# A change to a kernel

A Trainium2 kernel in raw Bass. Each change is traced through the code before it is run; then its result is given, and at the end why.

## The inputs

From the reference program:

~~~python
D_MODEL = 1024
BATCH = 1
SEQ = 2048
DEPTH = 2
N_MIXERS = 2
RMS_EPS = 1e-6
GLA_HEADS = 4
GLA_DK = D_MODEL // 2
GLA_DV = D_MODEL
GLA_DK_HEAD = GLA_DK // GLA_HEADS
GLA_DV_HEAD = GLA_DV // GLA_HEADS
GLA_GATE_RANK = 16
GLA_GATE_TEMP = 16.0
GLA_CHUNK = 64
GLA_IN_COLS = 2 * GLA_DK + 2 * GLA_DV + GLA_GATE_RANK
LRU_WIDTH = D_MODEL
LRU_BLOCKS = 4
LRU_BLOCK_W = LRU_WIDTH // LRU_BLOCKS
LRU_CONV_W = 4
LRU_C = 8.0
MOE_GROUPS = 4
MOE_EXPERTS_PER_GROUP = 8
MOE_EXPERTS = MOE_GROUPS * MOE_EXPERTS_PER_GROUP
MOE_TOPK = 2
MOE_FF = D_MODEL // 4
MOE_BLOCK = 128
N_GLA_LAYERS = (DEPTH + 1) // 2
N_LRU_LAYERS = DEPTH // 2
kernel_name = "hybrid_gla_rglru_hier_moe"
_drawn_inputs = setup_inputs
def setup_inputs(seed: int = 0) -> dict:
    key = jax.random.key(seed)
    ks = jax.random.split(key, 32)
    f32 = jnp.float32
    def nrm(k, shape, fan_in):
        return jax.random.normal(k, shape, f32) * (fan_in ** -0.5)
    def gain(k, shape):
        return 1.0 + 0.02 * jax.random.normal(k, shape, f32)
    def small(k, shape, s=0.02):
        return s * jax.random.normal(k, shape, f32)
    ng, nl, L = N_GLA_LAYERS, N_LRU_LAYERS, DEPTH
    u = jax.random.uniform(ks[18], (nl, LRU_WIDTH), f32, minval=0.9, maxval=0.999)
    s = u ** (1.0 / LRU_C)
    lam = jnp.log(s) - jnp.log1p(-s)
    return {
        "x": jax.random.normal(ks[0], (BATCH, SEQ, D_MODEL), f32),
        "gla_norm": gain(ks[1], (ng, D_MODEL)),
        "gla_w_in": nrm(ks[2], (ng, D_MODEL, GLA_IN_COLS), D_MODEL),
        "gla_w_alpha": nrm(ks[3], (ng, GLA_GATE_RANK, GLA_DK), GLA_GATE_RANK),
        "gla_b_alpha": small(ks[4], (ng, GLA_DK), 0.1),
        "gla_head_norm": gain(ks[5], (ng, GLA_DV_HEAD)),
        "gla_w_out": nrm(ks[6], (ng, GLA_DV, D_MODEL), GLA_DV),
        "lru_norm": gain(ks[7], (nl, D_MODEL)),
        "lru_w_in": nrm(ks[8], (nl, D_MODEL, 2 * LRU_WIDTH), D_MODEL),
        "lru_conv_w": nrm(ks[9], (nl, LRU_CONV_W, LRU_WIDTH), LRU_CONV_W),
        "lru_conv_b": small(ks[10], (nl, LRU_WIDTH)),
        "lru_w_rgate": nrm(ks[11], (nl, LRU_BLOCKS, LRU_BLOCK_W, LRU_BLOCK_W), LRU_BLOCK_W),
        "lru_b_rgate": small(ks[12], (nl, LRU_WIDTH)),
        "lru_w_igate": nrm(ks[13], (nl, LRU_BLOCKS, LRU_BLOCK_W, LRU_BLOCK_W), LRU_BLOCK_W),
        "lru_b_igate": small(ks[14], (nl, LRU_WIDTH)),
        "lru_lambda": lam,
        "lru_w_out": nrm(ks[15], (nl, LRU_WIDTH, D_MODEL), LRU_WIDTH),
        "moe_norm": gain(ks[16], (L, D_MODEL)),
        "moe_w_group": nrm(ks[17], (L, D_MODEL, MOE_GROUPS), D_MODEL),
        "moe_w_expert": nrm(ks[19], (L, D_MODEL, MOE_EXPERTS), D_MODEL),
        "moe_w_gate": nrm(ks[20], (L, MOE_EXPERTS, D_MODEL, MOE_FF), D_MODEL),
        "moe_w_up": nrm(ks[21], (L, MOE_EXPERTS, D_MODEL, MOE_FF), D_MODEL),
        "moe_w_down": nrm(ks[22], (L, MOE_EXPERTS, MOE_FF, D_MODEL), MOE_FF),
        "final_norm": gain(ks[23], (D_MODEL,)),
    }
def setup_inputs(seed=0):
    import zlib
    import numpy as np
    out = dict(_drawn_inputs(seed))
    spreads = {}
    factors = {'lru_norm': 3.126, 'lru_b_rgate': 8.0, 'lru_b_igate': 6.071, 'final_norm': 2.905}
    for name, (base, spread) in spreads.items():
        noise = np.random.default_rng([zlib.crc32(name.encode()), seed]).standard_normal(out[name].shape)
        drawn = base * np.exp(spread * noise) if base else spread * noise
        out[name] = jnp.asarray(drawn.astype(out[name].dtype))
    for name, factor in factors.items():
        out[name] = (out[name] * factor).astype(out[name].dtype)
    return out
~~~

## The kernel

This version passes the check below. Parts that the changes do not touch are left out, as marked.

~~~python
import math
from contextlib import ExitStack
import concourse.bass as bass
from concourse import mybir
from concourse.alu_op_type import AluOpType as ALU
ACT = mybir.ActivationFunctionType
AX = mybir.AxisListType
F32 = mybir.dt.float32
F32R = mybir.dt.float32r
BF16 = mybir.dt.bfloat16
I32 = mybir.dt.int32
U32 = mybir.dt.uint32
P = 128
BANK = 512
START = 4
DMA = 16
T = 2048
D = 1024
KD = D // P
NT = T // P
EPS = 1e-6
HALVES = 2
TH = T // HALVES
# ... lines 24 to 31 left out
CHUNK = 64
NC = GROUP // CHUNK
GATE_TEMP = 16.0
LRU_BLOCKS = 4
LBW = 256
LCT = LBW // P
TAPS = 4
LRU_STEPS = 33
LRU_C = 8.0
GROUPS = 4
EPG = 8
E = GROUPS * EPG
FF = 256
# ... lines 45 to 50 stand in the diff
    return k * DMA + DMA
def nth_store(k):
    return k * DMA + DMA * (START + 1)
class Steps:
    def __init__(self, eng, sem):
        self.eng, self.sem, self.base, self.n = eng, sem, 0, 0
    def __call__(self, ins):
        self.add(ins)
        self.wait()
    def add(self, ins):
        ins.then_inc(self.sem, 1)
        self.n += 1
    def wait(self):
        self.eng.wait_ge(self.sem, self.base + self.n)
    def loop(self, done):
        self.base, self.n = done, 0
    def after(self, done):
        self.base, self.n = done, 0
def matmul3(nc, out, w_hi, w_lo, x_hi, x_lo, first, last):
    nc.tensor.matmul(out, w_hi, x_hi, start=first, stop=False)
    nc.tensor.matmul(out, w_hi, x_lo, start=False, stop=False)
    return nc.tensor.matmul(out, w_lo, x_hi, start=False, stop=last)
class Memory:
# ... lines 74 to 76 left out
    def sb(self, name, shape, dt=F32):
        return self.ctx.enter_context(self.nc.sbuf_tensor(f"{self.stage}_{name}", shape, dt))
    def ps(self, name, shape, dt=F32):
        return self.ctx.enter_context(self.nc.psum_tensor(f"{self.stage}_{name}", shape, dt))
    def plain(self, name):
        s = self.nc.alloc_semaphore(name=f"{self.stage}_{name}")
        self.held.append(s)
        return s
    def sem(self, name):
        s = self.plain(name)
        self.primed.append(s)
        return s
    def store(self, name):
        s = self.plain(name)
# ... lines 91 to 104 left out
def stand(eng):
    eng.nop(nofuse=True)
class Consts:
    def __init__(self, nc, ctx):
        def sb(name, shape, dt=F32):
            return ctx.enter_context(nc.sbuf_tensor(name, shape, dt))
        self.ident = sb("ident", [P, P])
        self.causal = sb("causal", [P, P])
        self.keep = sb("keep", [P, GROUP])
        self.before = sb("before", [P, P], BF16)
        self.ones_bf = sb("ones_bf", [P, P], BF16)
        self.ones_row = sb("ones_row", [P, E])
# ... lines 117 to 124 stand in the diff
        block = ctx.enter_context(nc.Block())
        @block.gpsimd
        def _(pool):
            done = Steps(pool, made)
            done.add(pool.memset(k.ident[:], 0.0))
            done.add(pool.memset(k.causal[:], 1.0))
            done.add(pool.memset(k.keep[:], 1.0))
            done.add(pool.memset(k.before[:], 1.0))
# ... lines 133 to 138 stand in the diff
            done.wait()
            done.add(pool.affine_select(out=k.ident[:], in_=k.ident[:], compare_op=ALU.not_equal,
                                        fill=1.0, base=0, pattern=[[-1, P]], channel_multiplier=1))
            done.add(pool.affine_select(out=k.causal[:], in_=k.causal[:], compare_op=ALU.is_ge,
                                        fill=0.0, base=0, pattern=[[1, P]], channel_multiplier=-1))
            done.add(pool.affine_select(out=k.before[:], in_=k.before[:], compare_op=ALU.is_gt,
                                        fill=0.0, base=0, pattern=[[1, P]], channel_multiplier=-1))
            chunk_starts = k.keep[:].rearrange("p (c t) -> p c t", t=CHUNK)[:, :, 0]
            done.add(pool.memset(chunk_starts, 0.0))
            done.wait()
            done(pool.memset(k.causal[0:CHUNK, CHUNK:P], 0.0))
class Norm:
    def __init__(self, m, k, x, h, square, depth=2):
# ... lines 152 to 156 left out
        self.norm_w_in = m.plain("norm_w_in")
# ... lines 158 to 168 left out
    def vector(self, nc, dve, step, j, t):
        dve.wait_ge(self.std_done, nth(t))
        step(nc.vector.reciprocal(self.rstd[:, j:j + 1], self.std[:, j:j + 1]))
        nc.vector.scalar_tensor_tensor(out=self.h[:, j], in0=self.x[:, j], scalar=self.rstd[:, j:j + 1],
                                       in1=self.norm_w[:], op0=ALU.mult, op1=ALU.mult)\
            .then_inc(self.h_done, 1)
def gla(nc, k, x_dram, norm_w, w_in, w_alpha, b_alpha, head_norm, oT_dram):
    with ExitStack() as ctx:
# ... lines 177 to 220 left out
        hT_ps_done, hT_hi_done, hT_lo_done = m.sem("hT_ps_done"), m.sem("hT_hi_done"), m.sem("hT_lo_done")
        small_in = m.plain("small_in")
        wlr_done, zeroed = m.plain("wlr_done"), m.plain("zeroed")
# ... lines 224 to 243 left out
        def _(sp):
            m.prime(sp)
            def load_qk(h):
                sp.dma_start(wqk_raw[:, :, 0:DK], w_rows[:, :, bass.ds(h * DK, DK)]).then_inc(wqk_in, DMA)
                sp.dma_start(wqk_raw[:, :, DK:], w_rows[:, :, bass.ds(h * DK + KC, DK)]).then_inc(wqk_in, DMA)
                sp.dma_start(wal_in[:], w_alpha[:, bass.ds(h * DK, DK)]).then_inc(wqk_in, DMA)
# ... lines 250 to 252 left out
            def load_vg(h):
                sp.dma_start(wvg_raw[:, :, 0:DV], w_rows[:, :, bass.ds(h * DV + VC, DV)]).then_inc(wvg_in, DMA)
                sp.dma_start(wvg_raw[:, :, DV:], w_rows[:, :, bass.ds(h * DV + GC, DV)]).then_inc(wvg_in, DMA)
# ... lines 256 to 285 left out
            sp.wait_ge(wqk_in, nth_dma(4 * HALVES * HEADS + 3))
            sp.wait_ge(wvg_in, nth_dma(2 * HALVES * HEADS + 1))
            for i in range(2):
                sp.wait_ge(x_in[i], nth_dma(HALVES * HT // 2))
        @block.scalar
        def _(act):
            def split_qk(n):
                act.wait_ge(wqk_in, nth_dma(4 * n + 3))
# ... lines 294 to 305 left out
            act.wait_ge(small_in, nth_dma(1))
            nc.scalar.activation(wlr_hi[:], wlr_raw[:], ACT.Copy).then_inc(wlr_done, 1)
            split_qk(0)
            with act.Fori(0, HALVES) as half:
                def root_mean_square(i):
                    act.wait_ge(x_in[i % 2], nth_dma(half * (HT // 2) + i // 2))
                    norm.scalar(nc, act, i % 2, half * HT + i)
                root_mean_square(0)
                for i in range(HT):
# ... lines 315 to 317 left out
                    act.wait_ge(hT_ps_done, nth(t))
# ... lines 319 to 326 left out
                with act.Fori(0, HEADS) as h:
                    n = half * HEADS + h
                    act.wait_ge(wvg_in, nth_dma(2 * n + 1))
# ... lines 330 to 396 left out
        def _(dve):
            step = Steps(dve, order)
            nc.vector.memset(sT[:], 0.0)
            nc.vector.memset(state[:], 0.0).then_inc(zeroed, 1)
            dve.wait_ge(zeroed, 1)
# ... lines 402 to 404 left out
            dve.wait_ge(norm.norm_w_in, nth_dma(0))
# ... lines 406 to 416 left out
            with dve.Fori(0, HALVES) as half:
                step.loop(half * STEPS_PER_HALF)
                def normalise(i):
                    t = half * HT + i
                    dve.wait_ge(hT_ps_done, nth(t - 2))
# ... lines 422 to 434 left out
                with dve.Fori(0, HEADS) as h:
# ... lines 436 to 440 left out
                    def sum_up(g):
# ... lines 442 to 450 left out
                        nc.vector.tensor_tensor(chunks(to_end[:]), end, c, ALU.subtract).then_inc(cum_done, 1)
                    def decay(g):
# ... lines 453 to 457 left out
                        step.wait()
# ... lines 459 to 467 left out
                        nc.vector.tensor_tensor(tile_decay[:, g], of_pair[:, :, 0], of_pair[:, :, 1],
                                                ALU.mult).then_inc(group_done, 1)
                    def take_scores(i, t):
# ... lines 471 to 473 left out
                        for c in range(2):
                            own, at = slice(c * CHUNK, (c + 1) * CHUNK), slice(c * CHUNK, (c + 1) * CHUNK)
# ... lines 476 to 479 left out
                    def take_outputs(i, t, g):
# ... lines 481 to 483 left out
                        nc.vector.scalar_tensor_tensor(
                            out=state[:, bass.ds(h, 1)], in0=state[:, bass.ds(h, 1)],
                            scalar=tile_decay[:, g, i:i + 1], in1=ps[:, UP, 0:DV].unsqueeze(1),
                            op0=ALU.mult, op1=ALU.add).then_inc(state_done, 1)
# ... lines 488 to 517 left out
        def _(pe):
# ... lines 519 to 525 left out
            pe.wait_ge(zeroed, 1)
            with pe.Fori(0, HALVES) as half:
                pe.wait_ge(oT_done, nth(half * (HEADS * NG) - 1))
                for i in range(HT):
# ... lines 530 to 535 left out
                    last.then_inc(hT_ps_done, 1)
# ... lines 537 to 546 left out
                with pe.Fori(0, HEADS) as h:
# ... lines 548 to 565 left out
                    def tile_outputs(i, t, g):
                        at = slice(i * P, (i + 1) * P)
# ... lines 568 to 577 left out
                    for g in range(NG):
                        ng = n * NG + g
                        for i in range(GT):
                            t = n * HT + g * GT + i
                            at = slice(i * P, (i + 1) * P)
# ... lines 583 to 592 left out
                            later = slice(i * P + CHUNK, (i + 1) * P)
                            nc.tensor.matmul(ps[:, SC, 0:P], k_in[:, g, at], q_in[:, g, at],
                                             start=True, stop=True)
                            nc.tensor.matmul(ps[:, SC, P:P + CHUNK], k_x[:, g, at], q_x[:, g, later],
                                             start=True, stop=True)
                            nc.tensor.transpose(ps[:, SC, 192:320], k_dec[:, g, at], k.ident[:])\
# ... lines 599 to 608 left out
def project_and_route(nc, k, stage, yT_dram, w_out, x_dram, x_out, h_out, norm_w, w_group, w_expert,
                      lists_out):
    W = GROUPS + E
    with ExitStack() as ctx:
# ... lines 613 to 630 left out
        at_g, at_e = m.sb("at_g", [P, 8], U32), m.sb("at_e", [P, 8], U32)
# ... lines 632 to 640 left out
        hot = m.sb("hot", [P, NT, 2, E])
        both = m.sb("both", [P, E], BF16)
        total = m.sb("total", [P, E])
        ranks = m.sb("ranks", [P, E])
        at_rank = m.sb("at_rank", [P, 2, E])
        rank_now = m.sb("rank_now", [P, 2])
        rank_int, blk_int = m.sb("rank_int", [P, 2], I32), m.sb("blk_int", [P, 2], I32)
        blk = m.sb("blk", [P, 2])
        place = m.sb("place", [P, 2])
# ... lines 650 to 656 stand in the diff
        route_in, cleared, lists_clear = m.plain("route_in"), m.plain("cleared"), m.plain("lists_clear")
        w_hi_done, w_lo_done = m.plain("w_hi_done"), m.sem("w_lo_done")
        src_in = [m.plain(f"src_in{j}") for j in range(2)]
        x_in = [m.plain(f"x_in{j}") for j in range(2)]
        src_hi_done, src_lo_done = m.sem("src_hi_done"), m.sem("src_lo_done")
# ... lines 662 to 664 left out
        scattered = [m.plain(f"scattered{j}") for j in range(2)]
        hT_ps_done, hT_done, logits_done = m.sem("hT_ps_done"), m.sem("hT_done"), m.sem("logits_done")
        maxima_done, exps_done = m.sem("maxima_done"), m.sem("exps_done")
        chosen_done, rank_ps_done, place_done = m.sem("chosen_done"), m.sem("rank_ps_done"), m.sem("place_done")
        order = m.plain("vector_order")
# ... lines 670 to 672 left out
        def of_part(a):
            return slice(a * (KD // PARTS), (a + 1) * (KD // PARTS))
        def tiles(eng, body):
            for t in range(2):
                body(t, t)
            with eng.Fori(0, NT // 2 - 2) as q:
# ... lines 679 to 683 left out
        def _(sp):
# ... lines 685 to 691 left out
            with nc.allow_non_contiguous_dma(reason="16-byte rows of the group router"):
# ... lines 693 to 696 left out
            def body(t, j):
                more = not (isinstance(t, int) and t >= NT - 2)
                if more:
                    sp.wait_ge(src_lo_done, nth(t))
                    sp.dma_start(src[:, j], yT[:, :, bass.ds(t * P + 2 * P, P)]).then_inc(src_in[j], DMA)
                sp.wait_ge(x_done, nth(t))
                sp.dma_start(x_out[bass.ds(t * P, P), :], x_new[:, j]).then_inc(x_stored[j], DMA)
                if more:
                    sp.dma_start(x_old[:, j], x_dram[bass.ds(t * P + 2 * P, P), :]).then_inc(x_in[j], DMA)
                sp.wait_ge(norm.h_done, nth(t))
                for a in range(2):
                    sp.dma_start(h_out[a][bass.ds(t * P, P), :], h[:, j, a * BANK:(a + 1) * BANK])\
# ... lines 709 to 714 left out
        def _(pool):
            pool.memset(empty[:, :, 1], 0)
            pool.iota(empty[:, :, 0], [[0, E * SLOTS]], base=2 * T, channel_multiplier=1).then_inc(cleared, 1)
            pool.wait_ge(cleared, 1)
            pool.dma_start(lists_out.rearrange("(p n) o -> p n o", p=P), empty[:]).then_inc(lists_clear, DMA)
            pool.wait_ge(lists_clear, nth_dma(0))
# ... lines 721 to 732 left out
        def _(act):
            def split(t, j, loaded):
                act.wait_ge(src_in[j], nth_dma(loaded))
# ... lines 736 to 743 left out
            for a in range(PARTS):
                act.wait_ge(w_in[a], nth_dma(0))
                nc.scalar.activation(w_hi[:, of_part(a)], w_raw[:, a], ACT.Copy).then_inc(w_hi_done, 1)
            split(1, 1, 0)
            def body(t, j):
# ... lines 749 to 752 left out
                act.wait_ge(hT_ps_done, nth(t))
# ... lines 754 to 763 left out
        def _(dve):
# ... lines 765 to 767 left out
            step.wait()
# ... lines 769 to 773 left out
            for a in range(PARTS):
                dve.wait_ge(w_hi_done, a + 1)
                nc.vector.tensor_tensor(w_lo[:, of_part(a)], w_raw[:, a], w_hi[:, of_part(a)].bitcast(F32),
                                        ALU.subtract).then_inc(w_lo_done, 1)
            split(1, 1)
            dve.wait_ge(norm.norm_w_in, nth_dma(0))
            def choose(t):
# ... lines 781 to 783 left out
                step.wait()
# ... lines 785 to 805 left out
                step.wait()
                nc.vector.tensor_tensor(both[:].unsqueeze(1), hot[:, bass.ds(t, 1), 0],
                                        hot[:, bass.ds(t, 1), 1], ALU.add).then_inc(chosen_done, 1)
            CHOOSE = 15
            def place_tokens(t, j):
                dve.wait_ge(exps_done, nth(t))
                step(nc.vector.tensor_scalar(denom[:], e_exp[:], 1.0, g_sum[:], ALU.add, ALU.mult))
                step(nc.vector.reciprocal(denom[:], denom[:]))
                if not (isinstance(t, int) and t < 2):
                    dve.wait_ge(scattered[j], (t - j) * DMA)
                nc.vector.tensor_copy(entry[:, j, 0, 1:2].bitcast(F32), denom[:])
                nc.vector.tensor_tensor(entry[:, j, 1, 1:2].bitcast(F32), denom[:], e_exp[:], ALU.mult)
                dve.wait_ge(rank_ps_done, nth(t))
                step(nc.vector.tensor_tensor(ranks[:], ps[:, RK, 0:E], total[:], ALU.add))
                step.add(nc.vector.tensor_tensor(total[:], ps[:, RK, E:2 * E], total[:], ALU.add))
                step(nc.vector.tensor_tensor(at_rank[:].unsqueeze(1), hot[:, bass.ds(t, 1)],
                                             ranks[:].unsqueeze(1).unsqueeze(1).to_broadcast([P, 1, 2, E]),
                                             ALU.mult))
                step(nc.vector.tensor_reduce(rank_now[:], at_rank[:], AX.X, ALU.add))
                step(nc.vector.tensor_copy(rank_int[:], rank_now[:]))
                step(nc.vector.tensor_scalar(blk_int[:], rank_int[:], 7, None, ALU.logical_shift_right))
                step(nc.vector.tensor_copy(blk[:], blk_int[:]))
                step(nc.vector.tensor_scalar(place[:], rank_now[:], float(E * SLOTS), None, ALU.mult))
                step(nc.vector.scalar_tensor_tensor(out=place[:], in0=blk[:], scalar=1.0 - P * E * SLOTS,
                                                    in1=place[:], op0=ALU.mult, op1=ALU.add))
                step(nc.vector.tensor_tensor(at_rank[:].unsqueeze(1), hot[:, bass.ds(t, 1)],
                                             k.expert_no[:].unsqueeze(1).unsqueeze(1)
                                             .to_broadcast([P, 1, 2, E]), ALU.mult))
                step(nc.vector.tensor_reduce(rank_now[:], at_rank[:], AX.X, ALU.add))
                step(nc.vector.scalar_tensor_tensor(out=place[:], in0=rank_now[:], scalar=float(SLOTS),
                                                    in1=place[:], op0=ALU.mult, op1=ALU.add))
                nc.vector.tensor_copy(entry[:, j, :, 0].unsqueeze(1), k.token[:, bass.ds(t, 1)])
                nc.vector.tensor_copy(place_int[:, j], place[:]).then_inc(place_done, 1)
            PLACE = 14
            first = step.n
            def counted(t):
                if isinstance(t, int) and t < 2:
                    return first + 0 if t == 0 else first + 1
                return t * (1 + CHOOSE + PLACE) + (first + 2 + CHOOSE - 2 * (1 + CHOOSE + PLACE))
            def body(t, j):
                step.loop(counted(t))
                dve.wait_ge(proj_done, nth(t))
                dve.wait_ge(x_in[j], nth_dma((t - j) // 2))
# ... lines 849 to 856 left out
                dve.wait_ge(hT_ps_done, nth(t - 2))
                norm.vector(nc, dve, step, j, t)
                static = isinstance(t, int)
# ... lines 860 to 862 left out
                    place_tokens(t - 2, j)
                if not (static and t < 1):
                    choose(t - 1)
            tiles(dve, body)
            place_tokens(NT - 2, 0)
# ... lines 868 to 882 stand in the diff
                if half == 0:
                    pe.wait_ge(src_lo_done, nth(t))
                    pe.wait_ge(x_done, nth(t - 2))
                for c in range(KD):
                    last = matmul3(nc, ps[:, 2 * j + half], src_hi[:, j, c], src_lo[:, j, c],
# ... lines 888 to 890 left out
            def rank_within(t):
                pe.wait_ge(chosen_done, nth(t))
                pe.wait_ge(place_done, nth(t - 1))
                nc.tensor.matmul(ps[:, RK, 0:E], k.before[:], both[:], start=True, stop=True)
                nc.tensor.matmul(ps[:, RK, E:2 * E], k.ones_bf[:], both[:], start=True, stop=True)\
                    .then_inc(rank_ps_done, 1)
            pe.wait_ge(src_lo_done, nth(0))
            for a in range(PARTS):
                pe.wait_ge(w_lo_done, nth(a))
                for c in range(KD)[of_part(a)]:
                    for half in range(2):
                        cols = slice(half * BANK, (half + 1) * BANK)
# ... lines 903 to 905 left out
            pe.wait_ge(route_in, nth_dma(1))
            def body(t, j):
                static = isinstance(t, int)
# ... lines 909 to 915 left out
                last.then_inc(hT_ps_done, 1)
# ... lines 917 to 928 left out
        m.end()
def experts(nc, k, stage, h_halves, lists_dram, w_gate, w_up, w_down, y_rows):
    with ExitStack() as ctx:
        m = Memory(nc, ctx, stage)
# ... lines 933 to 939 stand in the diff
        gu_lo = m.sb("gu_lo", [P, 2, KD, 2 * FF], F32R)
        wd_hi = m.sb("wd_hi", [P, 2, KF, D], F32R)
        wd_lo = m.sb("wd_lo", [P, 2, KF, D], F32R)
        lists = m.sb("lists", [P, E * SLOTS, 2], I32)
        sources = m.sb("sources", [P, E * SLOTS], I32)
        by_block = m.sb("by_block", [P, MAX_BLOCKS + LAG + 1, 2], I32)
        source_now = [m.sb(f"source_now{b}", [P, 1], I32) for b in range(2)]
        target_now = m.sb("target_now", [P, 1], I32)
        rows = m.sb("rows", [P, 2, D // 2])
# ... lines 949 to 951 left out
        act_ = m.sb("act", [P, FF])
        aT_hi = m.sb("aT_hi", [P, KF, P], F32R)
        aT_lo = m.sb("aT_lo", [P, KF, P], F32R)
        y = m.sb("y", [P, D])
# ... lines 956 to 962 stand in the diff
        listed, target_set = m.sem("listed"), m.sem("target_set")
        rows_in = [m.plain(f"rows_in{b}") for b in range(2)]
        hT_ps_done, hT_hi_done, hT_lo_done = m.sem("hT_ps_done"), m.sem("hT_hi_done"), m.sem("hT_lo_done")
        gu_ps_done, silu_done, act_done = m.sem("gu_ps_done"), m.sem("silu_done"), m.sem("act_done")
        aT_ps_done, aT_hi_done, aT_lo_done = m.sem("aT_ps_done"), m.sem("aT_hi_done"), m.sem("aT_lo_done")
# ... lines 968 to 991 stand in the diff
            return slice(b * HK, (b + 1) * HK)
        @block.sync
        def _(sp):
# ... lines 995 to 1003 stand in the diff
            def load_wd(e):
                load(e, wd_in, wd_raw[:, slot(e)], w_down)
            load_gu(0)
            sp.wait_ge(hT_ps_done, nth(1))
# ... lines 1008 to 1014 stand in the diff
                load_wd(e + 2)
        @block.gpsimd
        def _(pool):
            pool.iota(by_block[:, 0:LAG, 0], [[0, LAG]], base=2 * T, channel_multiplier=1)
            pool.memset(by_block[:, 0:LAG, 1], 0)
# ... lines 1020 to 1067 stand in the diff
            pool.wait_ge(y_stored, nth_stored(blocks + 1))
            stand(pool)
        @block.scalar
        def _(act):
            def take_rows(g, b):
                act.wait_ge(hT_ps_done, nth(2 * g + b))
# ... lines 1074 to 1079 left out
            def take_y(i):
# ... lines 1081 to 1083 left out
                stand(act)
                nc.scalar.activation(y[:].rearrange("p (b c) -> p b c", b=2), ps[:, Y:Y + 2], ACT.Copy,
                                     scale=by_block[:, bass.ds(i + (LAG - 2), 1), 1].bitcast(F32))\
                    .then_inc(y_done, 1)
            def split_gu(e):
# ... lines 1089 to 1113 stand in the diff
                act.wait_ge(gu_ps_done, nth(g))
                act.wait_ge(act_done, nth(g - 1))
                nc.scalar.activation(silu[:], ps[:, GU, 0:FF], ACT.Silu).then_inc(silu_done, 1)
                take_rows(g + 1, 1)
            blocks = expert_blocks(act, each, before)
            take_aT(blocks)
            for i in (blocks, blocks + 1):
                take_y(i)
        @block.vector
        def _(dve):
# ... lines 1124 to 1136 stand in the diff
                dve.wait_ge(hT_hi_done, nth(2 * g + b))
                nc.vector.tensor_tensor(hT_lo[:, of_half(b)], ps[:, HT_ + b].rearrange("p (a c) -> p a c", c=P),
                                        hT_hi[:, of_half(b)].bitcast(F32), ALU.subtract).then_inc(hT_lo_done, 1)
            def take_aT(i):
# ... lines 1141 to 1159 stand in the diff
                dve.wait_ge(aT_ps_done, nth(g))
                nc.vector.tensor_tensor(act_[:], silu[:], ps[:, GU, FF:], ALU.mult).then_inc(act_done, 1)
                take_rows(g + 1, 1)
            blocks = expert_blocks(dve, each, before)
            take_aT(blocks)
        @block.tensor
        def _(pe):
            def transpose_rows(g, b):
                pe.wait_ge(rows_in[b], nth_dma(g))
                pe.wait_ge(hT_lo_done, nth(2 * g - 2 + b))
                for c in range(HK):
                    last = nc.tensor.transpose(ps[:, HT_ + b, c * P:(c + 1) * P], rows[:, b, c * P:(c + 1) * P],
                                               k.ident[:])
                last.then_inc(hT_ps_done, 1)
            def transpose_act(i):
                pe.wait_ge(act_done, nth(i - 1))
                pe.wait_ge(aT_lo_done, nth(i - 1))
                for c in range(KF):
                    last = nc.tensor.transpose(ps[:, AT, c * P:(c + 1) * P], act_[:, c * P:(c + 1) * P],
                                               k.ident[:])
                last.then_inc(aT_ps_done, 1)
            def down(i, at):
                pe.wait_ge(y_done, nth(i - 1))
                for half in range(2):
                    cols = slice(half * BANK, (half + 1) * BANK)
                    for c in range(KF):
                        last = matmul3(nc, ps[:, Y + half], aT_hi[:, c], aT_lo[:, c],
# ... lines 1187 to 1197 stand in the diff
                    for c in range(KD)[of_half(half)]:
                        if c % PK == 0:
                            pe.wait_ge(gu_lo_done, nth(PARTS * e + c // PK))
                        last = matmul3(nc, ps[:, GU], hT_hi[:, c], hT_lo[:, c], gu_hi[:, slot(e), c],
                                       gu_lo[:, slot(e), c], c == 0, c == KD - 1)
                    if half == 1:
                        last.then_inc(gu_ps_done, 1)
                    transpose_rows(g + 1, half)
                made = e + ((b + (SLOTS - 1)) // SLOTS) - 1
                pe.wait_ge(aT_lo_done, nth(g))
                pe.wait_ge(wd_lo_done, nth(made))
                down(g + 1, bass.ds((made + 2) % 2, 1))
                transpose_act(g + 1)
            blocks = expert_blocks(pe, each)
            pe.wait_ge(aT_lo_done, nth(blocks))
            pe.wait_ge(wd_lo_done, nth(E - 1))
            down(blocks + 1, (E - 1) % 2)
        m.end()
def lru(nc, k, x_dram, y_rows, norm_w, w_in, conv_w, conv_b, w_r, b_r, w_i, b_i, lam, yT_dram):
    STEPS = NT // GT * LRU_BLOCKS
    with ExitStack() as ctx:
# ... lines 1219 to 1228 left out
        for name, shape in (("wx", [P, KD, LBW]), ("wg", [P, KD, LBW]), ("wr", [P, 2, LCT, LBW])):
            kinds.append(dict(raw=m.sb(name + "_raw", shape), hi=m.sb(name + "_hi", shape, F32R),
                              lo=m.sb(name + "_lo", shape, F32R), landed=m.plain(name + "_in"),
                              hi_done=m.plain(name + "_hi_done"), lo_done=m.plain(name + "_lo_done")))
# ... lines 1233 to 1245 left out
        par_in, soft_done, gain_in = m.plain("par_in"), m.plain("soft_done"), m.plain("gain_in")
        x_in = [m.plain(f"x_in{j}") for j in range(2)]
        y_in = [m.plain(f"y_in{j}") for j in range(2)]
        x_stored = [m.plain(f"x_stored{j}") for j in range(2)]
        x_done = m.plain("x_done")
        ss_done, std_done, h_done = (m.plain(s) for s in ("ss_done", "std_done", "h_done"))
        hT_ps_done, hT_hi_done, hT_lo_done = (m.plain(s) for s in ("hT_ps_done", "hT_hi_done", "hT_lo_done"))
        xb_ps_done, xb_done, conv_done = m.plain("xb_ps_done"), m.plain("xb_done"), m.plain("conv_done")
        xc_hi_done, xc_lo_done = m.plain("xc_hi_done"), m.plain("xc_lo_done")
        gb_ps_done, gate_done = m.plain("gb_ps_done"), m.plain("gate_done")
        rg_ps_done, rg_done, decay_done = m.plain("rg_ps_done"), m.plain("rg_done"), m.plain("decay_done")
        ratio_done, mult_done, y_done = m.plain("ratio_done"), m.plain("mult_done"), m.plain("y_done")
        y_stored = m.plain("y_stored")
# ... lines 1259 to 1262 left out
        def after(eng, sem, i):
            if i >= 0:
                eng.wait_ge(sem, i + 1)
        def after_dma(eng, sem, i):
            if i >= 0:
                eng.wait_ge(sem, (i + 1) * DMA)
        def tile_columns(t):
            return (t // GT) % 2, slice((t % GT) * P, (t % GT + 1) * P)
        def store_y(sp, n):
            q, b = n // LRU_BLOCKS, n % LRU_BLOCKS
            sp.dma_start(yT_dram[b * LBW:(b + 1) * LBW, q * GROUP:(q + 1) * GROUP]
                         .rearrange("(c p) t -> p c t", p=P), y[:]).then_inc(y_stored, DMA)
        @block.sync
        def _(sp):
            def load(kind, n):
                b = n % LRU_BLOCKS
                if kind is wr:
                    for c, w in enumerate((w_r, w_i)):
                        sp.dma_start(wr["raw"][:, c], w[b].rearrange("(k p) c -> p k c", p=P))\
                            .then_inc(wr["landed"], DMA)
                else:
                    first = b * LBW + (0 if kind is wx else D)
                    sp.dma_start(kind["raw"][:], w_rows[:, :, first:first + LBW]).then_inc(kind["landed"], DMA)
# ... lines 1286 to 1307 left out
            with nc.allow_non_contiguous_dma(reason="a few parameters of each channel"):
                for tap in range(TAPS):
                    sp.dma_start(par[:, :, tap], conv_w[tap].rearrange("(c p) -> p c", p=P)).then_inc(par_in, DMA)
                for at, v in ((CB, conv_b), (BR, b_r), (BI, b_i), (SP, lam)):
                    sp.dma_start(par[:, :, at], v.rearrange("(c p) -> p c", p=P)).then_inc(par_in, DMA)
# ... lines 1313 to 1341 left out
        def _(act):
# ... lines 1343 to 1373 left out
            def decays(n):
                at = (n % LRU_BLOCKS) * LCT
# ... lines 1376 to 1426 left out
        def _(dve):
# ... lines 1428 to 1430 left out
            step.wait()
# ... lines 1432 to 1442 left out
            def normalise(t):
# ... lines 1444 to 1446 left out
                nc.vector.scalar_tensor_tensor(out=h[:], in0=x[:, t % 2], scalar=rstd[:], in1=gain[:],
                                               op0=ALU.mult, op1=ALU.mult).then_inc(h_done, 1)
# ... lines 1449 to 1456 left out
            def convolve(n):
                at = (n % LRU_BLOCKS) * LCT
# ... lines 1459 to 1461 left out
                step.wait()
# ... lines 1463 to 1466 left out
                step.wait()
                for tap in range(1, TAPS):
# ... lines 1469 to 1474 left out
                    if tap < TAPS - 1:
                        step.wait()
# ... lines 1477 to 1484 left out
            def ratio(n):
# ... lines 1486 to 1489 left out
                nc.vector.scalar_tensor_tensor(out=s_[:], in0=s_[:], scalar=2.0 ** -116, in1=y[:],
                                               op0=ALU.max, op1=ALU.mult).then_inc(ratio_done, 1)
            def recur(n):
                at = (n % LRU_BLOCKS) * LCT
# ... lines 1494 to 1499 left out
                step.wait()
                step.add(nc.vector.tensor_copy(last_h[:, at:at + LCT].unsqueeze(2), inp[:, :, GROUP - 1:]))
                nc.vector.tensor_tensor(y[:], inp[:], gate[:], ALU.mult).then_inc(y_done, 1)
                step.wait()
# ... lines 1504 to 1540 left out
        def _(pe):
            def transpose(t, bank):
# ... lines 1543 to 1546 left out
                last.then_inc(hT_ps_done, 1)
            def branch(kind, n, bank, done):
                q = n // LRU_BLOCKS
                after(pe, kind["lo_done"], n)
                for o in range(LCT):
                    at = slice(o * P, (o + 1) * P)
# ... lines 1553 to 1555 left out
                last.then_inc(done, 1)
            def gates(n):
# ... lines 1558 to 1560 left out
                for which, bank in ((0, RG), (1, IG)):
                    for o in range(LCT):
                        at = slice(o * P, (o + 1) * P)
# ... lines 1564 to 1586 left out
def finish(nc, k, x_dram, y_rows, norm_w, out):
    DEPTH = 4
    with ExitStack() as ctx:
# ... lines 1590 to 1607 left out
        def _(sp):
            m.prime(sp)
            def load(j, t, q):
                sp.wait_ge(x_done, nth(t - DEPTH))
                sp.dma_start(y_ab[:, j], y_tiles[bass.ds(t, 1)].rearrange("t p c d -> p (t c) d")).then_inc(y_in[j], DMA)
                sp.wait_ge(norm.h_done, nth(t - DEPTH))
                sp.dma_start(x[:, j], x_dram[bass.ds(t * P, P), :]).then_inc(x_in[j], DMA)
# ... lines 1615 to 1617 left out
        def _(act):
            def body(j, t, q):
# ... lines 1620 to 1622 left out
                act.dma_start(out[bass.ds(t * P, P), :], h[:, j]).then_inc(stored[j], DMA)
# ... lines 1624 to 1627 left out
        def _(dve):
            step = Steps(dve, order)
            dve.wait_ge(norm.norm_w_in, nth_dma(0))
            def body(j, t, q):
                if j == 0:
                    step.loop(q * (2 * DEPTH))
                dve.wait_ge(x_in[j], nth_dma(q))
                dve.wait_ge(y_in[j], nth_dma(q))
# ... lines 1636 to 1641 left out
def build(nc, x, gla_norm, gla_w_in, gla_w_alpha, gla_b_alpha, gla_head_norm, gla_w_out,
# ... lines 1643 to 1649 left out
    h_halves = [scratch(f"h_rows{b}", [T, D // 2]) for b in range(2)]
    y_rows = scratch("y_rows", [2 * T + P, D])
    lists = scratch("expert_lists", [P * E * SLOTS, 2], I32)
# ... lines 1653 to 1683 left out
~~~

## The check

Each version is built for the chip and then run in the instruction-level simulator with its race detector on. The run must end, and the outputs must be finite and agree with the reference within bounds. A version can fail by a data race, a semaphore race, a deadlock, NaN or inf, wrong values, a read of memory that it has not written, or a refusal by the build. The simulator fills memory that was never written with NaN and refuses most reads of bytes that still belong to an earlier tile.

## Change 1, to the kernel above

~~~diff
--- before.py
+++ after.py
@@ -45,6 +45,7 @@
 KF = FF // P
 SLOTS = T // P
 MAX_BLOCKS = 2 * T // P + E
+PACK, PACK_BASE = 4, 32
 def nth(k):
     return k + (START + 1)
 def nth_dma(k):
@@ -117,8 +118,8 @@
         self.token = sb("token", [P, NT, 2], I32)
         self.expert_no = sb("expert_no", [P, E])
         self.eps = sb("eps", [P, 1])
-        self.blocks = sb("blocks", [P, E], I32)
-        self.block_at = sb("block_at", [P, E], I32)
+        self.place_value = sb("place_value", [P, PACK])
+        self.blocks = sb("blocks", [P, E // PACK], I32)
 def constants(nc, k):
     with ExitStack() as ctx:
         made = ctx.enter_context(nc.semaphore("constants_made"))
@@ -133,6 +134,8 @@
             done.add(pool.memset(k.ones_bf[:], 1.0))
             done.add(pool.memset(k.ones_row[:], 1.0))
             done.add(pool.memset(k.eps[:], EPS))
+            for i in range(PACK):
+                done.add(pool.memset(k.place_value[:, i:i + 1], float(PACK_BASE ** i)))
             done.add(pool.iota(k.token[:], [[2 * P, NT], [1, 2]], base=0, channel_multiplier=2))
             done.add(pool.iota(k.expert_no[:], [[1, E]], base=0, channel_multiplier=0,
                                allow_small_or_imprecise_dtypes=True))
@@ -650,7 +653,8 @@
         place_int = m.sb("place_int", [P, 2, 2], I32)
         entry = m.sb("entry", [P, 2, 2, 2], I32)
         empty = m.sb("empty", [P, E * SLOTS, 2], I32)
-        nblk, upto = m.sb("nblk", [P, E]), m.sb("upto", [P, E])
+        nblk, nblk_int = m.sb("nblk", [P, E]), m.sb("nblk_int", [P, E], I32)
+        packed = m.sb("packed", [P, E // PACK])
         ps = m.ps("ps", [P, 8, BANK])
         HT_, LG, RK = 4, 6, 7
         w_in = [m.plain(f"w_in{a}") for a in range(PARTS)]
@@ -868,15 +872,16 @@
             choose(NT - 1)
             place_tokens(NT - 1, 1)
             step(nc.vector.tensor_scalar(nblk[:], total[:], float(P - 1), None, ALU.add))
-            step(nc.vector.tensor_copy(k.blocks[:], nblk[:]))
-            step(nc.vector.tensor_scalar(k.block_at[:], k.blocks[:], 7, None, ALU.logical_shift_right))
-            step(nc.vector.tensor_copy(nblk[:], k.block_at[:]))
+            step(nc.vector.tensor_copy(nblk_int[:], nblk[:]))
+            step(nc.vector.tensor_scalar(nblk_int[:], nblk_int[:], 7, None, ALU.logical_shift_right))
+            step(nc.vector.tensor_copy(nblk[:], nblk_int[:]))
             step(nc.vector.tensor_scalar(nblk[:], nblk[:], 1.0, None, ALU.max))
-            step(nc.vector.tensor_tensor_scan(upto[:], k.ones_row[:], nblk[:], 0.0, ALU.mult, ALU.add))
-            step(nc.vector.tensor_tensor(upto[:], upto[:], nblk[:], ALU.subtract))
-            step.add(nc.vector.tensor_copy(k.blocks[:], nblk[:]))
-            step.add(nc.vector.tensor_copy(k.block_at[:], upto[:]))
-            step.wait()
+            by_word = nblk[:].rearrange("p (w i) -> p w i", i=PACK)
+            step(nc.vector.tensor_tensor(by_word, by_word,
+                                         k.place_value[:].unsqueeze(1).to_broadcast([P, E // PACK, PACK]),
+                                         ALU.mult))
+            step(nc.vector.tensor_reduce(packed[:], by_word, AX.X, ALU.add))
+            step(nc.vector.tensor_copy(k.blocks[:], packed[:]))
         @block.tensor
         def _(pe):
             def project(t, j, half):
@@ -933,7 +938,7 @@
         PARTS = 4
         PK = KD // PARTS
         HK = KD // 2
-        LAG = 3
+        LAG = 4
         gu_raw = m.sb("gu_raw", [P, 2, KD, 2 * FF])
         wd_raw = m.sb("wd_raw", [P, 2, KF, D])
         gu_hi = m.sb("gu_hi", [P, 2, KD, 2 * FF], F32R)
@@ -956,7 +961,8 @@
         ps = m.ps("ps", [P, 8, BANK])
         GU, HT_, AT, Y = 0, 1, 3, 4
         gate_in, up_in, wd_in, lists_in = (m.plain(s) for s in ("gate_in", "up_in", "wd_in", "lists_in"))
-        zeroed, table_in, sources_set = m.plain("zeroed"), m.plain("table_in"), m.plain("sources_set")
+        zeroed, wd_zeroed = m.plain("zeroed"), m.plain("wd_zeroed")
+        table_in, sources_set = m.plain("table_in"), m.plain("sources_set")
         gu_hi_done, gu_lo_done = m.sem("gu_hi_done"), m.sem("gu_lo_done")
         wd_hi_done, wd_lo_done = m.sem("wd_hi_done"), m.sem("wd_lo_done")
         source_set = [m.sem(f"source_set{b}") for b in range(2)]
@@ -968,24 +974,21 @@
         y_ps_done, y_done, y_stored = m.sem("y_ps_done"), m.sem("y_done"), m.plain("y_stored")
         block = m.block()
         def nth_stored(i):
-            return nth_dma(i + 1)
-        def expert_blocks(eng, each, before=None, each_of=None):
-            def one(e, at):
-                s = eng.value_load(k.block_at[0:1, at], min_val=0, max_val=MAX_BLOCKS - 1)
-                n = eng.value_load(k.blocks[0:1, at], min_val=1, max_val=SLOTS)
+            return nth_dma(i + 2)
+        def expert_blocks(eng, each, before=None):
+            words = [eng.value_load(k.blocks[0:1, w:w + 1], min_val=0, max_val=PACK_BASE ** PACK - 1)
+                     for w in range(E // PACK)]
+            first = 0
+            for e in range(E):
+                n = (words[e // PACK] // PACK_BASE ** (e % PACK)) % PACK_BASE
                 if before:
-                    before(e, s)
+                    before(e, first)
                 with eng.Fori(0, n) as b:
-                    (each or each_of(n))(e, b, nc.s_assert_within(s + b, min_val=0, max_val=MAX_BLOCKS - 1))
-                return s, n
-            with eng.Fori(0, E - 1) as e:
-                one(e, bass.ds(e, 1))
-            s, n = one(E - 1, slice(E - 1, E))
-            return nc.s_assert_within(s + n, min_val=1, max_val=MAX_BLOCKS)
-        def is_last(e):
-            return isinstance(e, int)
+                    each(e, b, nc.s_assert_within(first + b, min_val=0, max_val=MAX_BLOCKS - 1), n)
+                first = nc.snap(first + n)
+            return nc.s_assert_within(first, min_val=1, max_val=MAX_BLOCKS)
         def slot(e):
-            return slice(e % 2, e % 2 + 1) if isinstance(e, int) else bass.ds(e % 2, 1)
+            return slice(e % 2, e % 2 + 1)
         def of_part(c):
             return slice(c * PK, (c + 1) * PK)
         def of_half(b):
@@ -995,9 +998,9 @@
             m.prime(sp)
             sp.dma_start(lists[:], lists_dram.rearrange("(p n) o -> p n o", p=P)).then_inc(lists_in, DMA)
             def load(e, landed, into, w):
-                if not (isinstance(e, int) and e == 0):
+                if e:
                     sp.wait_ge(landed, nth_dma(e - 1))
-                sp.dma_start(into, w[bass.ds(e, 1)].rearrange("e (k p) c -> p e k c", p=P)).then_inc(landed, DMA)
+                sp.dma_start(into, w[e:e + 1].rearrange("e (k p) c -> p e k c", p=P)).then_inc(landed, DMA)
             def load_gu(e):
                 load(e, gate_in, gu_raw[:, slot(e), :, 0:FF], w_gate)
                 load(e, up_in, gu_raw[:, slot(e), :, FF:], w_up)
@@ -1008,7 +1011,7 @@
             load_gu(1)
             load_wd(0)
             load_wd(1)
-            with sp.Fori(0, E - 2) as e:
+            for e in range(E - 2):
                 sp.wait_ge(gu_lo_done, nth(PARTS * e + (PARTS - 1)))
                 load_gu(e + 2)
                 sp.wait_ge(wd_lo_done, nth(e))
@@ -1020,48 +1023,58 @@
             pool.memset(y[:], 0.0)
             pool.memset(aT_hi[:].bitcast(F32), 0.0)
             pool.memset(aT_lo[:].bitcast(F32), 0.0)
-            pool.memset(act_[:], 0.0)
-            pool.memset(wd_hi[:, 1].bitcast(F32), 0.0)
-            pool.memset(wd_lo[:, 1].bitcast(F32), 0.0).then_inc(zeroed, 1)
+            pool.memset(act_[:], 0.0).then_inc(zeroed, 1)
             pool.wait_ge(zeroed, 1)
-            pool.wait_ge(sources_set, 1)
-            def gather(column, g):
-                for b in range(2):
-                    if not (isinstance(g, int) and g == 0):
-                        pool.wait_ge(rows_in[b], nth_dma(g - 1))
-                    stand(pool)
-                    pool.tensor_copy(source_now[b][:], sources[:, bass.ds(column, 1)]).then_inc(source_set[b], 1)
-                    pool.wait_ge(source_set[b], nth(g))
-                    pool.wait_ge(hT_ps_done, nth(2 * g - 2 + b))
-                    stand(pool)
-                    pool.indirect_dma_start(rows[:, b], None, h_halves[b],
-                                            bass.IndirectOffsetOnAxis(source_now[b][:].bitcast(U32), 0))\
-                        .then_inc(rows_in[b], DMA)
+            def name_rows(b, column, g):
+                if not (isinstance(g, int) and g == 0):
+                    pool.wait_ge(rows_in[b], nth_dma(g - 1))
+                stand(pool)
+                pool.tensor_copy(source_now[b][:], sources[:, bass.ds(column, 1)]).then_inc(source_set[b], 1)
+            def gather(b, g):
+                pool.wait_ge(source_set[b], nth(g))
+                pool.wait_ge(hT_ps_done, nth(2 * g - 2 + b))
+                stand(pool)
+                pool.indirect_dma_start(rows[:, b], None, h_halves[b],
+                                        bass.IndirectOffsetOnAxis(source_now[b][:].bitcast(U32), 0))\
+                    .then_inc(rows_in[b], DMA)
+            def keep_list(column, g):
                 stand(pool)
                 pool.tensor_copy(by_block[:, bass.ds(g + LAG, 1)], lists[:, bass.ds(column, 1)]).then_inc(listed, 1)
-            def store_y(i):
-                if not (isinstance(i, int) and i < 0):
+            def name_targets(i):
+                if not (isinstance(i, int) and i == -2):
                     pool.wait_ge(y_stored, nth_stored(i - 1))
                 pool.wait_ge(listed, nth(i - 2))
                 stand(pool)
                 pool.tensor_copy(target_now[:].unsqueeze(1), by_block[:, bass.ds(i + (LAG - 2), 1), 0:1])\
                     .then_inc(target_set, 1)
-                pool.wait_ge(target_set, nth(i + 1))
+            def store_y(i):
+                pool.wait_ge(target_set, nth(i + 2))
                 pool.wait_ge(y_done, nth(i))
                 stand(pool)
                 pool.indirect_dma_start(y_rows, bass.IndirectOffsetOnAxis(target_now[:].bitcast(U32), 0),
                                         y[:], None).then_inc(y_stored, DMA)
-            def each(n):
-                def next_rows(e, b, g):
-                    last = 1 - (n - b + (SLOTS - 2)) // SLOTS
-                    column = (e * SLOTS + b + 1 + last * (SLOTS - 1 - b)) % (E * SLOTS)
-                    gather(nc.s_assert_within(column, min_val=0, max_val=E * SLOTS - 1), g + 1)
-                    store_y(g)
-                return next_rows
-            gather(0, 0)
-            store_y(-1)
-            blocks = expert_blocks(pool, None, None, each)
-            for i in range(2):
+            def each(e, b, g, n):
+                last = 1 - (n - b + (SLOTS - 2)) // SLOTS
+                column = (e * SLOTS + b + 1 + last * (SLOTS - 1 - b)) % (E * SLOTS)
+                column = nc.s_assert_within(column, min_val=0, max_val=E * SLOTS - 1)
+                name_rows(0, column, g + 1)
+                gather(0, g + 1)
+                name_targets(g - 1)
+                store_y(g - 1)
+                name_rows(1, column, g + 1)
+                gather(1, g + 1)
+                keep_list(column, g + 1)
+            pool.wait_ge(sources_set, 1)
+            for b in range(2):
+                name_rows(b, 0, 0)
+                gather(b, 0)
+            keep_list(0, 0)
+            name_targets(-2)
+            store_y(-2)
+            pool.wait_ge(sources_set, 2)
+            blocks = expert_blocks(pool, each)
+            for i in range(-1, 2):
+                name_targets(blocks + i)
                 store_y(blocks + i)
             for b in range(2):
                 pool.wait_ge(rows_in[b], nth_dma(blocks))
@@ -1089,25 +1102,24 @@
                 act.wait_ge(gate_in, nth_dma(e))
                 act.wait_ge(up_in, nth_dma(e))
                 for c in range(PARTS):
-                    stand(act)
                     nc.scalar.activation(gu_hi[:, slot(e), of_part(c)], gu_raw[:, slot(e), of_part(c)], ACT.Copy)\
                         .then_inc(gu_hi_done, 1)
             def split_wd(e, first):
                 act.wait_ge(wd_in, nth_dma(e))
                 act.wait_ge(y_ps_done, nth(first))
-                stand(act)
                 nc.scalar.activation(wd_hi[:, slot(e)], wd_raw[:, slot(e)], ACT.Copy).then_inc(wd_hi_done, 1)
             act.wait_ge(zeroed, 1)
+            act.wait_ge(wd_zeroed, 1)
             nc.scalar.activation(silu[:, 0:1], k.eps[:], ACT.Silu).then_inc(table_in, 1)
             act.wait_ge(table_in, 1)
             split_gu(0)
             for b in range(2):
                 take_rows(0, b)
             def before(e, first):
-                if not is_last(e):
+                if e + 1 < E:
                     split_gu(e + 1)
                 split_wd(e, first)
-            def each(e, b, g):
+            def each(e, b, g, n):
                 take_aT(g)
                 take_y(g)
                 take_rows(g + 1, 0)
@@ -1124,13 +1136,11 @@
             def split_gu(e):
                 for c in range(PARTS):
                     dve.wait_ge(gu_hi_done, nth(PARTS * e + c))
-                    stand(dve)
                     nc.vector.tensor_tensor(gu_lo[:, slot(e), of_part(c)], gu_raw[:, slot(e), of_part(c)],
                                             gu_hi[:, slot(e), of_part(c)].bitcast(F32), ALU.subtract)\
                         .then_inc(gu_lo_done, 1)
             def split_wd(e):
                 dve.wait_ge(wd_hi_done, nth(e))
-                stand(dve)
                 nc.vector.tensor_tensor(wd_lo[:, slot(e)], wd_raw[:, slot(e)],
                                         wd_hi[:, slot(e)].bitcast(F32), ALU.subtract).then_inc(wd_lo_done, 1)
             def take_rows(g, b):
@@ -1141,19 +1151,21 @@
                 dve.wait_ge(aT_hi_done, nth(i))
                 nc.vector.tensor_tensor(aT_lo[:], ps[:, AT, 0:FF].rearrange("p (a c) -> p a c", c=P),
                                         aT_hi[:].bitcast(F32), ALU.subtract).then_inc(aT_lo_done, 1)
+            nc.vector.memset(wd_hi[:, 1].bitcast(F32), 0.0)
+            nc.vector.memset(wd_lo[:, 1].bitcast(F32), 0.0).then_inc(wd_zeroed, 1)
             dve.wait_ge(lists_in, nth_dma(0))
-            nc.vector.tensor_scalar(sources[:], lists[:, :, 0], 1, T - 1, ALU.logical_shift_right,
-                                    ALU.bitwise_and)\
-                .then_inc(sources_set, 1)
+            for columns in (slice(0, 1), slice(1, E * SLOTS)):
+                nc.vector.tensor_scalar(sources[:, columns], lists[:, columns, 0], 1, T - 1,
+                                        ALU.logical_shift_right, ALU.bitwise_and).then_inc(sources_set, 1)
             dve.wait_ge(zeroed, 1)
             split_gu(0)
             for b in range(2):
                 take_rows(0, b)
             def before(e, first):
-                if not is_last(e):
+                if e + 1 < E:
                     split_gu(e + 1)
                 split_wd(e)
-            def each(e, b, g):
+            def each(e, b, g, n):
                 take_aT(g)
                 take_rows(g + 1, 0)
                 dve.wait_ge(silu_done, nth(g))
@@ -1187,11 +1199,12 @@
                                        wd_hi[:, at, c, cols], wd_lo[:, at, c, cols], c == 0, c == KF - 1)
                 last.then_inc(y_ps_done, 1)
             pe.wait_ge(zeroed, 1)
+            pe.wait_ge(wd_zeroed, 1)
             for b in range(2):
                 transpose_rows(0, b)
             down(0, 1)
             transpose_act(0)
-            def each(e, b, g):
+            def each(e, b, g, n):
                 pe.wait_ge(act_done, nth(g - 1))
                 for half in range(2):
                     pe.wait_ge(hT_lo_done, nth(2 * g + half))
~~~

### Trace

1. Hunks in order.
- `PACK, PACK_BASE = 4, 32` is added.
- `Consts` loses `block_at`. `blocks` becomes [P, 8] I32, and `place_value` [P, 4] F32 is new, filled by four Pool memsets.
- The router gets `nblk_int` and `packed` and drops the scan. It multiplies, reduces and writes `k.blocks`.
- In `experts`, `LAG` goes from 3 to 4 and semaphore `wd_zeroed` is new. `nth_stored` shifts by one. `expert_blocks` loads 8 words and unrolls 32 experts in Python, keeping a running `first`.
- SP loads use static `e`.
- Pool splits its work into `name_rows`, `gather`, `keep_list`, `name_targets` and `store_y`. Stores run one block later, and `sources_set` counts to 2.
- ACT and DVE lose `stand` in the weight splits. DVE memsets slot 1 of `wd_hi` and `wd_lo`, and ACT and PE wait for it.

2. Is the packing exact? An expert has at most T = 2048 tokens, so `n` is at most 16, below 32. The largest conceivable word is 16·(1+32+1024+32768) = 541,200, below 2^24, so the fp32 multiply and reduce are exact. It also lies under the declared bound 1,048,575. `max` with 1.0 precedes packing, so every digit is at least 1. Word `e // 4`, digit `e % 4`, matches the `"p (w i) -> p w i"` order.

3. Are the router operands legal and ordered? All are SBUF operands on VectorE. `nblk_int` is I32 before the shift. The in-place multiply reads and writes the same elements, and each op is wrapped in `step(...)`, which waits for it before the next. `place_value` is memset inside `done.add` before `done.wait()`. Nothing printed still reads `block_at` or `upto`. SBUF growth is tens of bytes.

4. Running index. For counts 1, 3, 2 the snapped `first` runs 0, 1, 4, 6. The sum is bounded by 32 + 32 = 64 blocks, within both asserts. In `last`, `n - b + 14` is 15 when `n - b = 1`, giving 1. It lies in 16..30 otherwise, giving 0. So the last trip selects column `(e+1)*16`, modulo 512, and the others select `e*16+b+1`. The wrong static range (digit up to 31) reaches addresses only through `s_assert_within` or `% 2`.

5. Does `LAG = 4` keep columns and blocks aligned? `keep_list` writes block g at `g + 4`, and target and scale read `i + 2`, which is block i−2. `down(g+1, …)` uses `aT` of index g, made from block g−1, so y index i is block i−2. Columns 0..3 serve i = −2..1 and are set by iota and memset. Their target rows are 2T+p, inside `[2 * T + P, D]`. The top column is 64+4 = 68 of 69.

6. Store counts. Stores begin at −2, so store i is number i+3, and `nth_dma(i + 2)` is 16(i+3).
- `name_targets(-2)` skips the wait.
- `name_targets(-1)` waits `nth_stored(-2)` = 16.
- `name_targets(0)` waits 32.
- The last wait `nth_stored(blocks + 1)` is 16(blocks+4), matching stores −2..blocks+1.

The loop ends with store blocks−2 and the tail adds three. Only one store is in flight, so mixed completion counts cannot arise.

7. Other Pool semaphores. `target_set` starts at 4 and becomes 5 at i = −2; `nth(i + 2)` = 5 there, and 6 at −1. `source_set[b]` is 5 for g = 0. `listed` for i = −2 needs 1 and holds 5; a middle i = 10 needs `nth(8)`, and block 8's `keep_list` ran in trip 7, before `name_targets(10)` in trip 11. `y_done` for −2 and −1 needs 3 and 4, which priming to START = 4 gives, if the left-out `prime` does that as the other uses imply.

8. Is `target_now` or `source_now` overwritten while a DMA reads it? `name_targets(i)` waits for store i−1. `name_rows(b, …, g+1)` waits `rows_in[b]` at `nth_dma(g)`. Both hold by the full completion count, which the Trainium skill on DMA names as the point where data has landed. Rows are reused only after `hT_ps_done` `nth(2g+b)`.

9. Can the delayed store deadlock? In trip g Pool needs `hT_ps_done` 2g and 2g+1, which PE issues in trip g−1 (prologue for g = 0). It then needs `y_done` g−1, from ACT trip g−1, which needs `down(g-1)` from PE trip g−2. ACT `take_y(g)` may wait for store g−1, issued in Pool's trip g after `gather(0, g+1)`. Nothing there needs ACT's `take_y(g)`. PE's `transpose_rows(g+1, 1)` needs `gather(1, g+1)`, behind store g−1, whose needs lie in earlier trips. No cycle results.

10. Does ACT overwrite `y` under the extra initial store, or read `by_block` early? Lines 1081 to 1083 are left out. If they wait `nth_stored(i - 1)`, `take_y(0)` waits 32, covering both zero stores. The scale column needs `listed`, equally unseen; the printed lag shift does not shorten that dependency.

11. Removed zeroing on Pool. `act_` is now the memset with the increment. The Trainium skill on GPSIMD says completion needs all cores, and the queue is FIFO per Q7, so earlier fills are covered. DVE's `wd_hi[:, 1]` memset precedes `wd_lo[:, 1]` with `.then_inc(wd_zeroed, 1)`, the form `gla` uses for `sT` and `state`. ACT waits before any `wd_hi` write, and PE waits before `down(0, 1)`. DVE's later `wd_lo` slot 1 write follows `wd_hi_done`, from an ACT that waited on `wd_zeroed`.

12. Could a weight slot be replaced early? `split_wd(1, first)` waits `y_ps_done` `nth(first)` with first at least 1, after `down(1)`, the last zero-weight use. Generally expert e−2's last use is down index `first(e-1)+1`, at most `first(e)`. `gu_hi` reuse is behind ACT's `gu_ps_done` wait of the preceding trip, and `gu_lo` behind `gu_hi_done`.

13. `sources` in two parts: column 0, then 1..511, each incrementing `sources_set` in DVE order. Pool reads column 0 after 1 and others only after 2. `lists` read by `keep_list(0, 0)` is behind the same wait, itself behind `lists_in`.

14. Removed `stand` calls: all operands in those splits now have integer slots, while dynamic accesses on Pool and in `take_y` keep theirs. SP's `if e:` and `w[e:e + 1]` give the same waits and slices.

15. Registers: eight words plus `first` stay live per engine, and 32 values are snapped. The Trainium skill does not say how many registers are available or when they are released, nor whether `nc.snap` accepts this expression here. That is a residual build risk, without a printed line making it fail.

16. Weighing: no ordering or count fault appears. The riskiest new access is the extra store of `y` with `target_now`, closed by `pool.wait_ge(y_stored, nth_stored(i - 1))` with the shifted count. The forecast is that the version passes; a build refusal over registers is the main alternative.

Verdict before the run: it passes the check (chance of passing: 80 in 100).

### Result

The version passed the check. It also gave the right result on a Trainium2 chip.

## Why change 1 passed

A near version failed with a semaphore race:

~~~text
SemaphoreRace: Pool (I-3684) waits for semaphore $105 experts0_zeroed >= 1, which can be met by DVE (I-9984) (incremented it to 1) and also by Pool (I-3681) (incremented it to 2): on hardware the wait may pass after either.
~~~

From that version to this one:

~~~diff
--- before.py
+++ after.py
@@ -962,5 +962,6 @@
         GU, HT_, AT, Y = 0, 1, 3, 4
         gate_in, up_in, wd_in, lists_in = (m.plain(s) for s in ("gate_in", "up_in", "wd_in", "lists_in"))
-        zeroed, table_in, sources_set = m.plain("zeroed"), m.plain("table_in"), m.plain("sources_set")
+        zeroed, wd_zeroed = m.plain("zeroed"), m.plain("wd_zeroed")
+        table_in, sources_set = m.plain("table_in"), m.plain("sources_set")
         gu_hi_done, gu_lo_done = m.sem("gu_hi_done"), m.sem("gu_lo_done")
         wd_hi_done, wd_lo_done = m.sem("wd_hi_done"), m.sem("wd_lo_done")
@@ -1108,5 +1109,6 @@
                 act.wait_ge(y_ps_done, nth(first))
                 nc.scalar.activation(wd_hi[:, slot(e)], wd_raw[:, slot(e)], ACT.Copy).then_inc(wd_hi_done, 1)
-            act.wait_ge(zeroed, 2)
+            act.wait_ge(zeroed, 1)
+            act.wait_ge(wd_zeroed, 1)
             nc.scalar.activation(silu[:, 0:1], k.eps[:], ACT.Silu).then_inc(table_in, 1)
             act.wait_ge(table_in, 1)
@@ -1151,10 +1153,10 @@
                                         aT_hi[:].bitcast(F32), ALU.subtract).then_inc(aT_lo_done, 1)
             nc.vector.memset(wd_hi[:, 1].bitcast(F32), 0.0)
-            nc.vector.memset(wd_lo[:, 1].bitcast(F32), 0.0).then_inc(zeroed, 1)
+            nc.vector.memset(wd_lo[:, 1].bitcast(F32), 0.0).then_inc(wd_zeroed, 1)
             dve.wait_ge(lists_in, nth_dma(0))
             for columns in (slice(0, 1), slice(1, E * SLOTS)):
                 nc.vector.tensor_scalar(sources[:, columns], lists[:, columns, 0], 1, T - 1,
                                         ALU.logical_shift_right, ALU.bitwise_and).then_inc(sources_set, 1)
-            dve.wait_ge(zeroed, 2)
+            dve.wait_ge(zeroed, 1)
             split_gu(0)
             for b in range(2):
@@ -1197,5 +1199,6 @@
                                        wd_hi[:, at, c, cols], wd_lo[:, at, c, cols], c == 0, c == KF - 1)
                 last.then_inc(y_ps_done, 1)
-            pe.wait_ge(zeroed, 2)
+            pe.wait_ge(zeroed, 1)
+            pe.wait_ge(wd_zeroed, 1)
             for b in range(2):
                 transpose_rows(0, b)
~~~

The easiest place to break was the start of `experts`, where the zero fills are now shared by two engines. Pool ends its fills with `pool.memset(act_[:], 0.0).then_inc(zeroed, 1)` and goes on at `pool.wait_ge(zeroed, 1)`. DVE fills slot 1 of `wd_hi` and `wd_lo` and signals with `.then_inc(wd_zeroed, 1)`. So `zeroed` has one incrementer, and its value 1 can only mean that Pool's fills are done.

In the near version DVE also incremented `zeroed`. The message names Pool's wait for `zeroed >= 1`, which DVE (I-9984) could meet by raising it to 1, or Pool (I-3681) by raising it to 2. After DVE's increment Pool could go on to the first `name_rows` while its own fills were unfinished. ACT, DVE and PE waited there for 2, which needs both increments; the message names only Pool's wait.

The rule comes from the check and the message: a wait must not be one that an increment it does not count can meet, when that increment is ordered neither after the wait nor after the increments that the wait counts. The passing version keeps it, and still covers both fills where they are needed: ACT and PE wait `zeroed` and `wd_zeroed`. DVE waits only `zeroed`, since the other fills are its own, and its later `wd_lo` write follows `wd_hi_done`, which ACT raises after waiting `wd_zeroed`. The near version was not run on a chip.

The trace in hindsight. The forecast was right. Step 11 decided it: it traced Pool's fills to `zeroed`, DVE's to `wd_zeroed`, and the waits on both. It did not say that Pool's wait for 1 needs a semaphore that DVE's unordered increment does not raise, and step 16 called the extra store of `y` the riskiest access.

Step 3 is false in "SBUF growth is tens of bytes". Per partition the router's own tensors grow by 32 bytes (`nblk_int` 128 plus `packed` 32, less `upto` 128), but the constants shrink by 208, so the router's net change is minus 176.

Step 10 guessed at left-out waits in `take_y`, and step 7 at the left-out priming. The result settles step 15: the build accepted the registers and `nc.snap`. The counts of steps 6 and 7 recount correctly.

To carry over. When a set of initial fills is split between two engines, check each wait on the old semaphore: if any waits for less than the full count, and the increment it does not count is ordered neither after the wait nor after the increments it counts, either engine's increment can meet it, so give the second engine its own semaphore, or let that wait take the full count, and give each consumer the waits for what it uses.
